# Root-mean-square statistics of the mixer tiles moved from float32 matmuls to split float32r matmuls, with the buffers, signals and ordering that this needs

A Trainium2 kernel in raw Bass, reviewed for correctness before it was run.

## The reference

~~~python
import jax
import jax.numpy as jnp
from jax import lax
import numpy as np
D_MODEL = 1024
BATCH = 1
SEQ = 512
DEPTH = 2
N_META = 16
BLOCK = 128
EPS = 1e-6
FOX_HEADS = 8
FOX_HEAD_DIM = 64
MLA_HEADS = 8
MLA_Q_RANK = 256
MLA_KV_RANK = 128
MLA_NOPE_DIM = 64
MLA_ROPE_DIM = 32
MLA_V_DIM = 64
ROPE_THETA = 10000.0
SWA_Q_HEADS = 8
SWA_KV_HEADS = 2
SWA_HEAD_DIM = 64
WINDOW = 128
N_BRANCH = 3
BRANCH_WIDTH = FOX_HEADS * FOX_HEAD_DIM
D_FF = 2816
CONV_WIDTH = 3
IN_SPLITS = (FOX_HEADS * FOX_HEAD_DIM, FOX_HEADS * FOX_HEAD_DIM, FOX_HEADS * FOX_HEAD_DIM, FOX_HEADS,
             MLA_Q_RANK, MLA_KV_RANK, MLA_ROPE_DIM,
             SWA_Q_HEADS * SWA_HEAD_DIM, SWA_KV_HEADS * SWA_HEAD_DIM, SWA_KV_HEADS * SWA_HEAD_DIM,
             N_BRANCH * D_MODEL)
IN_WIDTH = sum(IN_SPLITS)
kernel_name = 'hybrid_fox_mla_swa_convffn'
def rms_norm(x, g):
    xf = x.astype(jnp.float32)
    y = xf * lax.rsqrt(jnp.mean(xf * xf, axis=-1, keepdims=True) + EPS)
    return (y * g.astype(jnp.float32)).astype(x.dtype)
def rope(x, pos):
    half = x.shape[-1] // 2
    freqs = ROPE_THETA ** (-jnp.arange(half, dtype=jnp.float32) / half)
    ang = pos.astype(jnp.float32)[:, None] * freqs[None, :]
    cos = jnp.cos(ang)[:, None, :]
    sin = jnp.sin(ang)[:, None, :]
    xf = x.astype(jnp.float32)
    x1, x2 = xf[..., :half], xf[..., half:]
    return jnp.concatenate([x1 * cos - x2 * sin, x2 * cos + x1 * sin], axis=-1).astype(x.dtype)
def alibi_slopes(n_heads):
    return jnp.exp2(-8.0 * jnp.arange(1, n_heads + 1, dtype=jnp.float32) / n_heads)
def causal_block_attention(q, k, v, log_decay=None):
    B, L, H, dk = q.shape
    M = N_META
    nb = (L - M) // BLOCK
    scale = dk ** -0.5
    pos = jnp.arange(L)
    def attend(qb, qpos, kk, vv, kpos, qdec=None, kdec=None):
        s = jnp.einsum('bqhd,bkhd->bhqk', qb, kk, preferred_element_type=jnp.float32) * scale
        if qdec is not None:
            s = s + jnp.swapaxes(qdec, 1, 2)[..., :, None] - jnp.swapaxes(kdec, 1, 2)[..., None, :]
        s = jnp.where(kpos[None, :] <= qpos[:, None], s, -jnp.inf)
        p = jax.nn.softmax(s, axis=-1).astype(vv.dtype)
        return jnp.einsum('bhqk,bkhd->bqhd', p, vv)
    qb = q[:, M:].reshape(B, nb, BLOCK, H, dk).swapaxes(0, 1)
    posb = pos[M:].reshape(nb, BLOCK)
    if log_decay is not None:
        meta = attend(q[:, :M], pos[:M], k[:, :M], v[:, :M], pos[:M], log_decay[:, :M], log_decay[:, :M])
        decb = log_decay[:, M:].reshape(B, nb, BLOCK, H).swapaxes(0, 1)
        real = lax.map(lambda a: attend(a[0], a[1], k, v, pos, a[2], log_decay), (qb, posb, decb))
    else:
        meta = attend(q[:, :M], pos[:M], k[:, :M], v[:, :M], pos[:M])
        real = lax.map(lambda a: attend(a[0], a[1], k, v, pos), (qb, posb))
    real = real.swapaxes(0, 1).reshape(B, L - M, H, v.shape[-1])
    return jnp.concatenate([meta, real], axis=1)
def sliding_window_attention(q, k, v, sinks, slopes):
    B, L, Hq, d = q.shape
    Hkv = k.shape[2]
    G = Hq // Hkv
    M = N_META
    nb = (L - M) // BLOCK
    scale = d ** -0.5
    q = q.reshape(B, L, Hkv, G, d)
    sinks = sinks.astype(jnp.float32).reshape(Hkv, G)
    slopes = slopes.reshape(Hkv, G, 1, 1)
    def attend(qq, kk, vv, valid, dist):
        s = jnp.einsum('...qhgd,...khd->...hgqk', qq, kk, preferred_element_type=jnp.float32) * scale - slopes * dist
        s = jnp.where(valid, s, -jnp.inf)
        sink = jnp.broadcast_to(sinks[:, :, None, None], s.shape[:-1] + (1,))
        p = jax.nn.softmax(jnp.concatenate([s, sink], axis=-1), axis=-1)[..., :-1].astype(vv.dtype)
        return jnp.einsum('...hgqk,...khd->...qhgd', p, vv)
    mpos = jnp.arange(M)
    mdist = (mpos[:, None] - mpos[None, :]).astype(jnp.float32)
    meta = attend(q[:, :M], k[:, :M], v[:, :M], mdist >= 0, mdist)
    def band(t):
        tr = t[:, M:].reshape(B, nb, BLOCK, Hkv, d)
        prev = jnp.concatenate([jnp.zeros_like(tr[:, :1]), tr[:, :-1]], axis=1)
        meta_t = jnp.broadcast_to(t[:, None, :M], (B, nb, M, Hkv, d))
        return jnp.concatenate([meta_t, prev, tr], axis=2)
    blk = jnp.arange(nb)
    qpos = M + blk[:, None] * BLOCK + jnp.arange(BLOCK)[None, :]
    band_pos = M + (blk[:, None] - 1) * BLOCK + jnp.arange(2 * BLOCK)[None, :]
    band_dist = qpos[:, :, None] - band_pos[:, None, :]
    band_ok = (band_pos[:, None, :] >= M) & (band_dist >= 0) & (band_dist < WINDOW)
    meta_dist = qpos[:, :, None] - mpos[None, None, :]
    valid = jnp.concatenate([jnp.ones((nb, BLOCK, M), dtype=bool), band_ok], axis=-1)
    dist = jnp.concatenate([meta_dist, band_dist], axis=-1).astype(jnp.float32)
    qr = q[:, M:].reshape(B, nb, BLOCK, Hkv, G, d)
    real = attend(qr, band(k), band(v), valid[:, None, None], dist[:, None, None])
    return jnp.concatenate([meta.reshape(B, M, Hq, d), real.reshape(B, L - M, Hq, d)], axis=1)
def mixer_block(h, norm1_g, w_in, fox_forget_b, fox_q_g, fox_k_g, mla_q_a_g, mla_w_q_up, mla_kv_a_g,
                mla_w_kv_up, mla_q_g, mla_k_g, swa_q_g, swa_k_g, swa_sinks, w_branch, w_o):
    B, L, _ = h.shape
    pos = jnp.arange(L)
    xn = rms_norm(h, norm1_g)
    proj = xn @ w_in
    offsets = [int(o) for o in np.cumsum(IN_SPLITS)[:-1]]
    fq, fk, fv, ff, cq, ckv, krope, sq, sk, sv, gates = jnp.split(proj, offsets, axis=-1)
    fq = rms_norm(fq.reshape(B, L, FOX_HEADS, FOX_HEAD_DIM), fox_q_g)
    fk = rms_norm(fk.reshape(B, L, FOX_HEADS, FOX_HEAD_DIM), fox_k_g)
    fv = fv.reshape(B, L, FOX_HEADS, FOX_HEAD_DIM)
    log_decay = jnp.cumsum(jax.nn.log_sigmoid((ff + fox_forget_b).astype(jnp.float32)), axis=1)
    out_a = causal_block_attention(fq, fk, fv, log_decay)
    q = (rms_norm(cq, mla_q_a_g) @ mla_w_q_up).reshape(B, L, MLA_HEADS, MLA_NOPE_DIM + MLA_ROPE_DIM)
    q = rms_norm(q, mla_q_g)
    q = jnp.concatenate([q[..., :MLA_NOPE_DIM], rope(q[..., MLA_NOPE_DIM:], pos)], axis=-1)
    kv = (rms_norm(ckv, mla_kv_a_g) @ mla_w_kv_up).reshape(B, L, MLA_HEADS, MLA_NOPE_DIM + MLA_V_DIM)
    k_nope, v_mla = kv[..., :MLA_NOPE_DIM], kv[..., MLA_NOPE_DIM:]
    k = jnp.concatenate([k_nope, jnp.broadcast_to(krope[:, :, None, :], (B, L, MLA_HEADS, MLA_ROPE_DIM))], axis=-1)
    k = rms_norm(k, mla_k_g)
    k = jnp.concatenate([k[..., :MLA_NOPE_DIM], rope(k[..., MLA_NOPE_DIM:], pos)], axis=-1)
    out_b = causal_block_attention(q, k, v_mla)
    sq = rms_norm(sq.reshape(B, L, SWA_Q_HEADS, SWA_HEAD_DIM), swa_q_g)
    sk = rms_norm(sk.reshape(B, L, SWA_KV_HEADS, SWA_HEAD_DIM), swa_k_g)
    sv = sv.reshape(B, L, SWA_KV_HEADS, SWA_HEAD_DIM)
    out_c = sliding_window_attention(sq, sk, sv, swa_sinks, alibi_slopes(SWA_Q_HEADS))
    branches = jnp.stack([out_a.reshape(B, L, BRANCH_WIDTH), out_b.reshape(B, L, BRANCH_WIDTH),
                          out_c.reshape(B, L, BRANCH_WIDTH)], axis=2)
    g = jax.nn.sigmoid(gates.reshape(B, L, N_BRANCH, D_MODEL))
    y = jnp.einsum('blnc,ncd->blnd', branches, w_branch)
    merged = jnp.sum(g * y, axis=2)
    return h + merged @ w_o
def conv_ffn(h, norm2_g, w_up, conv_w, conv_b, w_down):
    L = h.shape[1]
    u = rms_norm(h, norm2_g) @ w_up
    up = jnp.pad(u, ((0, 0), (CONV_WIDTH - 1, 0), (0, 0)))
    c = conv_b
    for i in range(CONV_WIDTH):
        c = c + conv_w[i] * up[:, i:i + L]
    gate, val = jnp.split(c, 2, axis=-1)
    return h + (jax.nn.silu(gate) * val) @ w_down
def setup_inputs(seed: int = 0) -> dict:
    key = jax.random.key(seed)
    ks = jax.random.split(key, 23)
    f32 = jnp.float32
    nrm = lambda k, shape, s: jax.random.normal(k, shape, f32) * s
    gain = lambda k, shape: 1.0 + 0.1 * jax.random.normal(k, shape, f32)
    return {
        'x': nrm(ks[0], (BATCH, SEQ, D_MODEL), 1.0),
        'meta_tokens': nrm(ks[1], (N_META, D_MODEL), 1.0),
        'norm1_g': gain(ks[2], (DEPTH, D_MODEL)),
        'w_in': nrm(ks[3], (DEPTH, D_MODEL, IN_WIDTH), D_MODEL ** -0.5),
        'fox_forget_b': 3.0 + 0.1 * jax.random.normal(ks[4], (DEPTH, FOX_HEADS), f32),
        'fox_q_g': gain(ks[5], (DEPTH, FOX_HEAD_DIM)),
        'fox_k_g': gain(ks[6], (DEPTH, FOX_HEAD_DIM)),
        'mla_q_a_g': gain(ks[7], (DEPTH, MLA_Q_RANK)),
        'mla_w_q_up': nrm(ks[8], (DEPTH, MLA_Q_RANK, MLA_HEADS * (MLA_NOPE_DIM + MLA_ROPE_DIM)), MLA_Q_RANK ** -0.5),
        'mla_kv_a_g': gain(ks[9], (DEPTH, MLA_KV_RANK)),
        'mla_w_kv_up': nrm(ks[10], (DEPTH, MLA_KV_RANK, MLA_HEADS * (MLA_NOPE_DIM + MLA_V_DIM)), MLA_KV_RANK ** -0.5),
        'mla_q_g': gain(ks[11], (DEPTH, MLA_NOPE_DIM + MLA_ROPE_DIM)),
        'mla_k_g': gain(ks[12], (DEPTH, MLA_NOPE_DIM + MLA_ROPE_DIM)),
        'swa_q_g': gain(ks[13], (DEPTH, SWA_HEAD_DIM)),
        'swa_k_g': gain(ks[14], (DEPTH, SWA_HEAD_DIM)),
        'swa_sinks': nrm(ks[15], (DEPTH, SWA_Q_HEADS), 0.5),
        'w_branch': nrm(ks[16], (DEPTH, N_BRANCH, BRANCH_WIDTH, D_MODEL), BRANCH_WIDTH ** -0.5),
        'w_o': nrm(ks[17], (DEPTH, D_MODEL, D_MODEL), D_MODEL ** -0.5),
        'norm2_g': gain(ks[18], (DEPTH, D_MODEL)),
        'ffn_w_up': nrm(ks[19], (DEPTH, D_MODEL, 2 * D_FF), D_MODEL ** -0.5),
        'ffn_conv_w': nrm(ks[20], (DEPTH, CONV_WIDTH, 2 * D_FF), CONV_WIDTH ** -0.5),
        'ffn_conv_b': nrm(ks[21], (DEPTH, 2 * D_FF), 0.02),
        'ffn_w_down': nrm(ks[22], (DEPTH, D_FF, D_MODEL), D_FF ** -0.5),
    }
def reference(x, meta_tokens, norm1_g, w_in, fox_forget_b, fox_q_g, fox_k_g, mla_q_a_g, mla_w_q_up,
              mla_kv_a_g, mla_w_kv_up, mla_q_g, mla_k_g, swa_q_g, swa_k_g, swa_sinks, w_branch, w_o,
              norm2_g, ffn_w_up, ffn_conv_w, ffn_conv_b, ffn_w_down):
    B = x.shape[0]
    meta = jnp.broadcast_to(meta_tokens[None].astype(x.dtype), (B, N_META, x.shape[-1]))
    h = jnp.concatenate([meta, x], axis=1)
    for l in range(DEPTH):
        h = mixer_block(h, norm1_g[l], w_in[l], fox_forget_b[l], fox_q_g[l], fox_k_g[l], mla_q_a_g[l],
                        mla_w_q_up[l], mla_kv_a_g[l], mla_w_kv_up[l], mla_q_g[l], mla_k_g[l], swa_q_g[l],
                        swa_k_g[l], swa_sinks[l], w_branch[l], w_o[l])
        h = conv_ffn(h, norm2_g[l], ffn_w_up[l], ffn_conv_w[l], ffn_conv_b[l], ffn_w_down[l])
    return h[:, N_META:]
_drawn_inputs = setup_inputs
def setup_inputs(seed=0):
    import zlib
    import numpy as np
    out = dict(_drawn_inputs(seed))
    spreads = {}
    factors = {'fox_forget_b': 31.056,
     'mla_q_a_g': 4.684,
     'mla_kv_a_g': 2.97,
     'mla_q_g': 4.521,
     'mla_k_g': 4.714,
     'swa_q_g': 2.956,
     'swa_k_g': 2.999,
     'swa_sinks': 26.602,
     'ffn_conv_b': 2.684,
     'fox_k_g': 3.095}
    for name, (base, spread) in spreads.items():
        noise = np.random.default_rng([zlib.crc32(name.encode()), seed]).standard_normal(out[name].shape)
        drawn = base * np.exp(spread * noise) if base else spread * noise
        out[name] = jnp.asarray(drawn.astype(out[name].dtype))
    for name, factor in factors.items():
        out[name] = (out[name] * factor).astype(out[name].dtype)
    return out
~~~

## The kernel before

This version passed the check below.

Parts that the change does not touch are left out, as marked.

~~~python
import concourse.bass as bass
import numpy as np
from concourse import mybir
F32 = mybir.dt.float32
F32R = mybir.dt.float32r
ALU = mybir.AluOpType
ACT = mybir.ActivationFunctionType
P = 128
D = 1024
DEPTH = 2
SEQ = 512
META = 16
T = META + SEQ
TH = T // 2
TK = T + 2
KD = D // P
HEADS = 8
HD = 64
ROPE = 32
MQ = HD + ROPE
D_FF = 2816
FT = D_FF // P
EPS = 1e-6
NEG = -1.0e30
BIG = 3.0e38
PAIRS = HEADS // 2
FOX, MLA, SWA = range(3)
JOBS = [(FOX, p) for p in range(PAIRS)] + [(SWA, p) for p in range(PAIRS)] + [(MLA, p) for p in range(PAIRS)]
FIRST_JOB = {FOX: 0, SWA: PAIRS, MLA: 2 * PAIRS}
BLK = 8
CW = BLK * P
RAW, SPLIT = 4, 3
AHEAD = 2
OT_RING = 6
G_RING = 4
PT_RING = 3
OFF = np.cumsum([0, 512, 512, 512, 8, 256, 128, 32, 512, 128, 128])
O_FQ, O_FK, O_FV, O_FF, O_CQ, O_CKV, O_KR, O_SQ, O_SK, O_SV, O_GATE = (int(v) for v in OFF)
PC_N1, PC_N2 = 0, 8
PC_FQ, PC_FK, PC_QA, PC_KVA, PC_MQ, PC_MK, PC_SQ, PC_SK, PC_MKN = 16, 17, 18, 20, 21, 22, 23, 24, 25
GAINS = 26
PC_FB = 26
PC_SINK = 27
PC_SB = 35
PC_CW = 43
PC_CB = PC_CW + 3 * 2 * FT
PC_ALL = PC_CB + 2 * FT
WIDE = 528
SWM = META + 2 * P
T0 = 240
CC_ID = 0
CC_ONE = CC_ID + P
CC_PAIR = CC_ONE + P
CC_GF = CC_PAIR + P
CC_ZERO = CC_GF + GAINS
CC_FIRST = CC_ZERO + 1
CC_CS = CC_FIRST
CC_WIDE = CC_CS + T
CC_SWM = CC_WIDE + WIDE
CC_TRI = CC_SWM + SWM
CC_BAND = CC_TRI + P
CC_T0 = CC_BAND + 2 * P
CC_MET = CC_T0 + T0
CC_METS = CC_MET + 2 * META
CC_ALL = CC_METS + 2 * META
MEAN_OF = {"fq": HD, "fk": HD, "sq": HD, "sk": HD, "cq": 2 * P, "ckv": P, "mq": MQ, "mk": MQ}
NORMED = ("fq", "fk", "sq", "sk", "cq", "ckv", "mq", "mk")
BLOCKS = {"ff": KD, "fq": KD, "fk": KD, "fv": KD, "cq": KD, "ckv": KD, "sq": KD, "sk": KD, "sv": KD,
          "mq": 2, "mk": 1, "mv": 1, "g": KD, "y": PAIRS}
G_STORED_IN_H = {4: 0, 5: 1, 6: 4, 7: 5}
Y_LAST = [4, 5, 6, 7, 0, 1, 2, 3]
STAT_LAG, NORM_LAG = 2, 4
BEGIN = [58, 90, 121, 157, 194, 222, 250, 280, 314, 350, 387, 421]
ORDER = ("fk0 fv0 fq1 gF0 fk1 fk2 fv1 fq2 gF1 fk3 fv2 fq3 gF2 sq0 gF3 sk fv3 gF4 sv sq1 gF5 sq2 gF6 gF7 cq0 cq1 sq3 yF0 yF1 yF2 yF3 ckv yF4 mq0 yF5 mv0 yF6 mq1 yF7 mk0 gS0 gS1 mv1 mq2 gS2 mq3 gS3 mk1 yS0 yS1 gS4 mq4 gS5 mq5 yS2 yS3 mk2 gS6 mv2 mq6 gS7 yS4 yS5 mq7 yS6 mk3 gM2 yS7 mv3 gM4 gM1 gM6 gM5 gM7 gM0 gM3")
M_LEAD, M_STEP, NT_LEAD = 25, 1.8, 5
ST_HEAD, PV_LAG, ST_END = 7, 2, 13
ZEROS = 10
LAG = {("dve", "layer stat"): 1, ("dve", "M"): 1, ("dve", "MM"): 1, ("act", "O"): -1, ("pool", "high"): -1, ("act", "head copy"): 1, ("dve", "STM"): -1}
# ... lines 79 to 124 left out
class Signal:
    def __init__(self, nc, name, counts):
        self.sem = nc.alloc_semaphore(name)
# ... lines 128 to 145 left out
def mixer_plan():
# ... lines 147 to 178 left out
    raws = 0
    for t in tiles:
        if t.kind in NORMED:
            t.raw = raws % 3
            raws += 2 if t.kind == "mq" else 1
    normed = 0
    for t in tiles:
        e = end[t.i]
        put(e, 0, "done", t)
        if t.kind in NORMED:
            t.n = normed
            normed += 1
            if t.kind == "cq":
                if t.m == 0:
                    continue
                t.joint = tiles[t.i - 1]
            put(e + STAT_LAG, 3, "stat", t)
            at = e + NORM_LAG
            job = {"fq": 0, "fk": 0, "sq": PAIRS, "mk": 2 * PAIRS}.get(t.kind)
            job = t.m + job if job is not None else 2 * PAIRS + t.m // 2 if t.kind == "mq" else None
            if job is not None and job >= 2:
                at = max(at, BEGIN[job - 2] + ST_END)
            put(at, 6, "newton", t)
            put(at + 1, 6, "norm", t, 0)
            if t.kind in ("cq", "mk"):
                put(at + 2, 6, "norm", t, 1)
            if t.kind == "mq":
                put(e + 1, 6, "turn", t)
            put(at + 2, 7, "high", t)
# ... lines 208 to 214 left out
        if t.kind == "ff":
            put(e, -1, "layer stat", True)
            put(e - 6, -1, "layer stat", False)
            put(e + 6, 1, "decay", t)
            put(e + 9, 7, "decay2", t)
# ... lines 220 to 226 left out
            put(4, 9, "zero values")
            put(e + 2, 9, "zero low")
    for i, pairs in ((end_of["g", (FOX, 3)], ((FOX, 0), (FOX, 2))), (end_of["g", (FOX, 7)], ((FOX, 4), (FOX, 6))),
                     (end_of["g", (SWA, 3)], ((SWA, 0), (SWA, 2))), (end_of["g", (SWA, 7)], ((SWA, 4), (SWA, 6))),
# ... lines 231 to 315 left out
PLAN = weight_plan(mixer_plan()["order"])
CHUNKS = DEPTH * len(PLAN) // BLK
assert len(PLAN) % BLK == 0
def build(nc, W, H, PRM, CST, POS, OUT, SCR, counts):
    plan = mixer_plan()
    tiles, order = plan["tiles"], plan["order"]
    LB = len(PLAN)
    at = [(nc.sbuf_base + 63) // 64 * 64]
    def sb(name, shape, dt=F32, offset=None):
        size = int(np.prod(shape[1:])) * 4
        if offset is None:
# ... lines 327 to 337 left out
    yk = sb("yk", [P, 2, 2, TK], F32R)
    h = sb("h", [P, KD, T], offset=h_at)
    assert h_at + KD * T * 4 <= at[0]
    act_at = at[0]
    xq = sb("xq", [P, 2, 2, T], F32R)
    xk = sb("xk", [P, 2, 2, TK], F32R)
    mh = sb("mh", [P, KD, T], F32R, offset=act_at)
    assert act_at + KD * T * 4 <= at[0]
    ml_at = at[0]
    lat_at = at[0]
    lath = sb("lath", [P, 3, T], F32R)
    latl = sb("latl", [P, 3, T], F32R)
    nd = sb("nd", [P, 2, T], F32R, offset=lat_at)
    krt = sb("krt", [P, T], offset=lat_at + 2 * T * 4)
    teps = sb("teps", [P, T], offset=lat_at + 5 * T * 4)
    vx = sb("vx", [P, 2, 5, 3 * HD])
    ml = sb("ml", [P, KD, T], F32R, offset=ml_at)
    assert ml_at + KD * T * 4 <= at[0]
    oth = sb("oth", [P, OT_RING, T], F32R)
# ... lines 357 to 360 left out
    gq = sb("gq", [P, T])
    gsb_at = at[0]
    gsb = sb("gsb", [P, G_RING, T])
    skh = sb("skh", [P, T], F32R, offset=gsb_at)
    skl = sb("skl", [P, T], F32R, offset=gsb_at + T * 4)
    mixer_end = at[0]
    at[0] = act_at
    ah = sb("ah", [P, FT, T], F32R)
    al = sb("al", [P, FT, T], F32R)
    assert at[0] <= mixer_end
    at[0] = mixer_end
    rawt = sb("rawt", [P, 3, T])
    sq = sb("sq", [P, 2, T])
    ssum = sb("ssum", [P, T])
    rstd = sb("rstd", [P, T])
    square = sb("square", [P, T])
    late_at = at[0]
    q32 = sb("q32", [P, 2, T])
    oraw = sb("oraw", [P, T])
    osum = sb("osum", [P, T])
    hsum = sb("hsum", [P, T])
    cg = sb("cg", [P, 2, T], offset=late_at)
    cv = sb("cv", [P, 2, T], offset=late_at + 2 * T * 4)
    lrstd = hsum
    tmp, hsq = rawt, sq
    vt = sb("vt", [P, TK])
    extra = sb("extra", [P, TK])
    cst = sb("cst", [P, CC_ALL])
    prm = sb("prm", [P, DEPTH, PC_ALL])
    gain = sb("gain", [P, DEPTH, GAINS])
    nsink = sb("nsink", [P, DEPTH, HEADS])
    nmx = sb("nmx", [P, PAIRS, HD])
    nmm = sb("nmm", [P, P])
    nma = sb("nma", [P, 2, 1])
    ptm = sb("ptm", [P, 2, META])
    epsb = sb("epsb", [P, 1])
    unit = sb("unit", [P, 2])
    assert at[0] <= nc.sbuf_usable_end, (at[0], nc.sbuf_usable_end)
    ps = [nc.alloc_psum_tensor(f"ps{i}", [P, 1024], F32) for i in range(4)]
    banks = [ps[2][:, 0:512], ps[2][:, 512:1024], ps[3][:, 0:512]]
    heads_out = ps[3][:, 512:1024]
    ident = cst[:, CC_ID:CC_ID + P]
    ones = cst[:, CC_ONE:CC_ONE + P]
    pair = cst[:, CC_PAIR:CC_PAIR + P]
    cs = cst[:, CC_CS:CC_CS + T]
    CENTRE = 512 - TH
    SLOTS = (2, 3, 0, 1)
    DN_SLOTS = (2, 3, 0, 1, 0, 1, 2, 3)
    def full(slot):
        return ps[slot][:, CENTRE:CENTRE + T]
    def half(slot, j):
        return ps[slot][:, CENTRE + j * TH:CENTRE + (j + 1) * TH]
    signals = []
    def S(name):
        s = Signal(nc, name, counts)
        signals.append(s)
        return s
    s_first = nc.alloc_semaphore("first_constants_loaded")
    s_cst = nc.alloc_semaphore("constants_loaded")
    s_prm = nc.alloc_semaphore("params_loaded")
    s_hin = [nc.alloc_semaphore(f"input_loaded{i}") for i in range(KD // 2)]
    s_out = nc.alloc_semaphore("output_stored")
    s_raw = [nc.alloc_semaphore(f"chunk_loaded{i}") for i in range(RAW)]
    s_hi = nc.alloc_semaphore("chunk_high_part")
    s_lo = nc.alloc_semaphore("chunk_split")
    s_start = nc.alloc_semaphore("chunk_started")
    ready_made = S("small_tiles_ready")
    tile_ready = S("tile_ready")
    residual_updated = S("residual_updated")
    residual_squared = S("residual_squared")
    sum_ready = S("sum_squares_ready")
    scaled = S("input_scaled")
    high_ready = S("high_part_ready")
    low_ready = S("low_part_ready")
    copied = S("tile_copied")
    squared = S("tile_squared")
    stat_ready = S("statistic_ready")
    guess_ready = S("rsqrt_guess_ready")
    stat_copied = S("statistic_copied")
    layer_scale = S("layer_scale_ready")
    values_scaled = S("values_scaled")
    raw_taken = S("tile_scaled_down")
    query_turned = S("query_turned")
    rope_copied = S("rope_key_copied")
    rope_scaled = S("rope_key_scaled")
    key_filled = S("key_filled")
    gate_taken = S("gate_copied")
    values_tail = S("values_tail_transposed")
    values_ended = S("values_tail_placed")
# ... lines 450 to 568 left out
    ST_ITEMS = [(e, t) for e in range(2) for t in range(5)]
# ... lines 570 to 600 left out
    with block as blk:
        @blk.sync
        def _(sp):
# ... lines 604 to 613 left out
            for k in range(0, KD, 2):
                sp.dma_start(h[:, k:k + 2, :], H[:, k:k + 2, :]).then_inc(s_hin[k // 2], 16)
                if k == 0:
                    sp.dma_start(cst[:, 0:CC_FIRST], CST[:, 0:CC_FIRST]).then_inc(s_first, 16)
                    load(0)
            load(1)
            sp.dma_start(cst[:, CC_FIRST:CC_ALL], CST[:, CC_FIRST:CC_ALL]).then_inc(s_cst, 16)
            sp.dma_start(extra[0:2, :], POS[0, :, :]).then_inc(s_cst, 16)
            for n in range(2, RAW - 1):
                load(n)
            for l in range(DEPTH):
# ... lines 625 to 646 left out
                last = len(JOBS) - 1
                sp.wait_ge(scores_ready.sem, scores_ready.at(l, last, 1, 4))
                if l > 0:
                    sp.wait_ge(spilled.sem, spilled.at(l - 1))
# ... lines 651 to 665 left out
        def _(pool):
# ... lines 667 to 699 left out
            nc.gpsimd.memset(unit[:, 0:1], 0.0)
            nc.gpsimd.memset(unit[:, 1:2], 1.0).then_inc(pool_step.sem, pool_step.tick(("unit",)))
            began["last"] = (pool_step.sem, pool_step.n)
            for n in range(ZEROS):
# ... lines 704 to 708 left out
            for l in range(DEPTH):
                n_blocks = 0
                for s in plan["pool"]:
# ... lines 712 to 775 left out
                    elif s[0] == "high":
                        t = s[1]
                        if t.kind in ("fq", "sq"):
                            j = FIRST_JOB[SWA if t.kind == "sq" else FOX] + t.m
                            i = j % 2
                            for e in range(2):
# ... lines 782 to 784 left out
                                nc.gpsimd.tensor_tensor(yq[own, i, e, :], q32[own, t.n % 2, :],
                                                        xq[own, i, e, :].bitcast(F32), ALU.subtract).then_inc(
                                    query_low.sem, query_low.tick((l, j, e)))
                                began["last"] = (query_low.sem, query_low.n)
                        elif t.kind == "fk":
                            j = t.m
                            i = j % 2
                            for e in range(2):
# ... lines 793 to 795 left out
                                nc.gpsimd.tensor_tensor(yk[other, i, e, 1:T + 1], q32[own, t.n % 2, :],
                                                        xk[own, i, e, 1:T + 1].bitcast(F32), ALU.subtract).then_inc(
                                    key_low.sem, key_low.tick((l, j, e)))
                                began["last"] = (key_low.sem, key_low.n)
                        elif t.kind == "sk":
                            pool.wait_ge(key_high.sem, key_high.at(l, "sk"))
                            settled()
                            nc.gpsimd.tensor_tensor(skl[:, :], q32[:, t.n % 2, :], skh[:, :].bitcast(F32),
                                                    ALU.subtract).then_inc(key_low.sem, key_low.tick((l, "sk")))
                            began["last"] = (key_low.sem, key_low.n)
                        elif t.kind == "cq":
                            for k in range(2):
                                pool.wait_ge(latent_high.sem, latent_high.at(l, "lat", k))
                                settled()
                                nc.gpsimd.tensor_tensor(latl[:, k, :], q32[:, k, :], lath[:, k, :].bitcast(F32),
                                                        ALU.subtract).then_inc(
                                    latent_ready.sem, latent_ready.tick((l, k)))
                                began["last"] = (latent_ready.sem, latent_ready.n)
                        elif t.kind == "ckv":
                            pool.wait_ge(latent_high.sem, latent_high.at(l, "lat", 2))
                            settled()
                            nc.gpsimd.tensor_tensor(latl[:, 2, :], q32[:, 0, :], lath[:, 2, :].bitcast(F32),
                                                    ALU.subtract).then_inc(
                                latent_ready.sem, latent_ready.tick((l, 2)))
                            began["last"] = (latent_ready.sem, latent_ready.n)
                        elif t.kind == "mq":
# ... lines 822 to 824 left out
                            nc.gpsimd.tensor_tensor(yq[0:MQ, j % 2, e, :], q32[0:MQ, t.n % 2, :],
                                                    xq[0:MQ, j % 2, e, :].bitcast(F32), ALU.subtract).then_inc(
                                query_low.sem, query_low.tick((l, j, e)))
                            began["last"] = (query_low.sem, query_low.n)
                        elif t.kind == "mk":
                            j = FIRST_JOB[MLA] + t.m
                            for e in range(2):
                                pool.wait_ge(key_high.sem, key_high.at(l, j, e))
                                settled()
                                nc.gpsimd.tensor_tensor(yk[0:MQ, j % 2, e, 1:T + 1], q32[0:MQ, e, :],
                                                        xk[0:MQ, j % 2, e, 1:T + 1].bitcast(F32),
                                                        ALU.subtract).then_inc(
                                    key_low.sem, key_low.tick((l, j, e)))
                                began["last"] = (key_low.sem, key_low.n)
                    elif s[0] == "head copy":
                        j = s[1]
                        pool.wait_ge(heads_high.sem, heads_high.at(l, j))
                        settled()
                        nc.gpsimd.tensor_tensor(otl[:, ot_at(j), :], oraw[:, :], oth[:, ot_at(j), :].bitcast(F32),
                                                ALU.subtract).then_inc(heads_low.sem, heads_low.tick((l, j)))
                        began["last"] = (heads_low.sem, heads_low.n)
                for n_blocks in range(len(order), LB):
                    advance(l, n_blocks)
        @blk.scalar
        def _(act):
# ... lines 850 to 857 left out
                ins.then_inc(act_step.sem, act_step.tick(("a", act_step.n)))
                act.wait_ge(act_step.sem, act_step.n)
            def guess_root(n, bias):
                follows(nc.scalar.activation(square[:, :], ssum[:, :], ACT.Ln, scale=1.0 / n, bias=bias))
                follows(nc.scalar.activation(rstd[:, :], square[:, :], ACT.Exp, scale=-0.5))
                return nc.scalar.activation(square[:, :], rstd[:, :], ACT.Square)
            def rsqrt_guess(key, slot, n):
                act.wait_ge(stat_ready.sem, stat_ready.at(*key))
                copy(ssum[:, :], full(slot)).then_inc(stat_copied.sem, stat_copied.tick(key))
                act.wait_ge(stat_copied.sem, stat_copied.at(*key))
                return guess_root(n, epsb[:, 0:1])
            act.dma_start(prm[:, :, :], PRM[:, :, :]).then_inc(s_prm, 16)
            def high_input(l, k):
                act.wait_ge(scaled.sem, scaled.at(l, "n1", k))
                copy(xh[:, k, :], tmp[:, k % 2, :]).then_inc(high_ready.sem, high_ready.tick((l, "n1", k)))
            for k in range(KD):
                high_input(0, k)
                if k >= 2:
                    act.wait_ge(stat_ready.sem, stat_ready.at(0, "part", k - 2))
                nc.scalar.activation(hsq[:, k % 2, :], h[:, k, :], ACT.Square).then_inc(
                    residual_squared.sem, residual_squared.tick((-1, "dn", k)))
            act.wait_ge(ready_made.sem, ready_made.at())
            for l in range(DEPTH):
                for s in plan["act"]:
                    if s[0] == "layer stat":
                        if s[1] != (l == 0):
                            continue
                        logarithms()
                        rsqrt_guess((l, "n1"), 2, D).then_inc(guess_ready.sem, guess_ready.tick((l, "n1")))
                    elif s[0] == "done":
                        t = s[1]
                        if t.kind in NORMED:
                            act.wait_ge(tile_ready.sem, tile_ready.at(l, t.i))
                            if t.n >= 2:
                                act.wait_ge(stat_ready.sem, stat_ready.at(l, "sq", t.n - 2))
                            if t.kind == "mq":
                                nc.scalar.activation(sq[0:MQ, t.n % 2, :], full(t.slot)[0:MQ, :],
                                                     ACT.Square).then_inc(squared.sem, squared.tick((l, t.i)))
                            else:
                                for before in raw_before[t.i]:
                                    act.wait_ge(raw_taken.sem, raw_taken.at(l, before))
                                copy(rawt[:, t.raw, :], full(t.slot)).then_inc(copied.sem, copied.tick((l, t.i)))
                                nc.scalar.activation(sq[:, t.n % 2, :], full(t.slot),
                                                     ACT.Square).then_inc(squared.sem, squared.tick((l, t.i)))
                        elif t.kind == "mv":
                            act.wait_ge(tile_ready.sem, tile_ready.at(l, t.i))
                            n = value_sets.index(f"{t.kind}{t.m}")
                            if n > 0:
                                act.wait_ge(values_tail.sem, values_tail.at(l, n - 1))
                            copy(vt[:, 1:T + 1], full(t.slot)).then_inc(
                                values_copied.sem, values_copied.tick((l, t.kind, t.m)))
                    elif s[0] == "stat":
                        t = s[1]
                        n = MEAN_OF[t.kind]
                        logarithms()
                        if stat_before[t.i] is not None:
                            act.wait_ge(raw_taken.sem, raw_taken.at(l, stat_before[t.i]))
                        else:
                            act.wait_ge(layer_scale.sem, layer_scale.at(l))
                        if t.kind in ("mq", "mk"):
                            ins = rsqrt_guess((l, t.i), t.slot, n)
                        else:
# ... lines 920 to 1013 left out
                    elif s[0] == "rope":
                        act.wait_ge(rope_scaled.sem, rope_scaled.at(l))
                        nc.scalar.activation(krr[ROPE:HD, :], krt[HD:MQ, :], ACT.Square).then_inc(
                            rope_squared.sem, rope_squared.tick((l,)))
                    elif s[0] in ("VT", "VE"):
# ... lines 1019 to 1107 left out
                def square_residual(which, k):
                    act.wait_ge(residual_updated.sem, residual_updated.at(l, which, k))
                    if k >= 2:
                        act.wait_ge(sum_ready.sem, sum_ready.at(l, which, k - 2))
                    nc.scalar.activation(hsq[:, k % 2, :], h[:, k, :], ACT.Square).then_inc(
                        residual_squared.sem, residual_squared.tick((l, which, k)))
                for k in range(KD):
# ... lines 1115 to 1121 left out
                for f in range(FT):
                    for side, dst in ((0, cg), (1, cv)):
# ... lines 1124 to 1126 left out
                        cw = PC_CW + 3 * m
                        nc.scalar.activation(dst[:, f % 2, :], full(SLOTS[t % 4]), ACT.Identity,
                                             scale=prm[:, l, cw + 2:cw + 3],
                                             bias=prm[:, l, PC_CB + m:PC_CB + m + 1]).then_inc(
# ... lines 1131 to 1143 left out
        def _(pe):
            def weights(n):
# ... lines 1146 to 1149 left out
                return wh[c % SPLIT][:, a:a + P], wl[:, c % RAW, a:a + P]
            def gemm(n, slot, x_hi, x_lo, first, last, skip=0):
                a_hi, a_lo = weights(n)
                parts = [(half(slot, 0)[:, skip:TH], slice(skip, TH)), (half(slot, 1), slice(TH, T))]
                for j, (out, sl) in enumerate(parts):
                    a = nc.tensor.matmul(out, a_hi, x_hi[:, sl], start=first, stop=False)
                    if n % BLK == 0 and j == 0:
                        a.then_inc(s_start, 1)
                    nc.tensor.matmul(out, a_hi, x_lo[:, sl], start=False, stop=False)
                for out, sl in parts:
                    ins = nc.tensor.matmul(out, a_lo, x_hi[:, sl], start=False, stop=last)
                return ins
            def stat(slot, rhs, lhs, first=True, last=True):
                for j in range(2):
                    ins = nc.tensor.matmul(half(slot, j), lhs, rhs[:, j * TH:(j + 1) * TH], start=first, stop=last)
                return ins
            def first_stat(k):
                if k == 0:
                    pe.wait_ge(s_first, 16)
                pe.wait_ge(residual_squared.sem, residual_squared.at(-1, "dn", k))
                ins = stat(2, hsq[:, k % 2, :], ones, k == 0, k == KD - 1)
                ins.then_inc(stat_ready.sem, stat_ready.tick((0, "part", k)))
                if k == KD - 1:
                    stat_ready.marks[(0, "n1")] = stat_ready.n
            def bank_free(l, place):
                for name, key in place["before"]:
                    pe.wait_ge(by_name[name].sem, by_name[name].at(l, *key))
            for l in range(DEPTH):
                two_before = META - 2 if l == DEPTH - 1 else 0
                real = META if l == DEPTH - 1 else 0
                n_blocks = 0
                seen = set()
                for s in plan["pe"]:
                    if s[0] == "block":
# ... lines 1184 to 1189 left out
                        if t.kind == "ff":
                            if l == 0:
                                first_stat(k)
                            pe.wait_ge(low_ready.sem, low_ready.at(l, "n1", k))
                        if t.kind == "mq":
                            pe.wait_ge(latent_ready.sem, latent_ready.at(l, k))
                            x_hi, x_lo = lath[:, k, :], latl[:, k, :]
# ... lines 1197 to 1207 left out
                        ins = gemm(l * LB + n_blocks, t.slot, x_hi, x_lo, k == 0, k == t.nk - 1,
                                   two_before if t.kind in ("g", "y") else 0)
                        n_blocks += 1
                        if k == t.nk - 1:
                            ins.then_inc(tile_ready.sem, tile_ready.tick((l, t.i)))
                    elif s[0] == "layer stat":
                        if l == 0 or s[1]:
                            continue
                        pe.wait_ge(sum_ready.sem, sum_ready.at(l - 1, "dn", KD - 1))
                        stat(2, hsum[:, :], ones).then_inc(stat_ready.sem, stat_ready.tick((l, "n1")))
                    elif s[0] == "stat":
                        t = s[1]
                        pe.wait_ge(squared.sem, squared.at(l, t.i))
                        if t.kind == "mq":
                            pe.wait_ge(query_turned.sem, query_turned.at(l, t.i))
                        if t.kind == "cq":
                            stat(t.slot, sq[:, (t.n - 1) % 2, :], ones, True, False)
                            ins = stat(t.slot, sq[:, t.n % 2, :], ones, False, True)
                        elif t.kind == "mk":
                            if t.m == 0:
                                pe.wait_ge(rope_squared.sem, rope_squared.at(l))
                            stat(t.slot, sq[:, t.n % 2, :], pair, True, False)
                            ins = stat(t.slot, krr[ROPE:HD, :], ones[ROPE:HD, :], False, True)
                        elif t.kind == "mq":
                            ins = stat(t.slot, sq[0:MQ, t.n % 2, :], ones[0:MQ, :])
                        elif t.kind == "ckv":
                            ins = stat(t.slot, sq[:, t.n % 2, :], ones)
                        else:
                            ins = stat(t.slot, sq[:, t.n % 2, :], pair)
                        ins.then_inc(stat_ready.sem, stat_ready.tick((l, t.i)))
                        stat_ready.marks[(l, "sq", t.n)] = stat_ready.n
                        if t.kind == "cq":
                            stat_ready.marks[(l, "sq", t.n - 1)] = stat_ready.n
                    elif s[0] in ("VT", "VE"):
                        t, second, place = s[1], s[2], s[3]
                        ready = values_copied if t.kind == "mv" else values_scaled
                        pe.wait_ge(ready.sem, ready.at(l, t.kind, t.m))
                        pe.wait_ge(zeroed.sem, zeroed.at(l, "values"))
                        bank_free(l, place)
                        bank = banks[place["bank"]]
                        c0 = 0 if t.kind == "sv" else 1
# ... lines 1249 to 1259 left out
                    elif s[0] in ("M", "MM"):
# ... lines 1261 to 1266 left out
                        if s[0] == "MM":
                            for e in range(2):
                                rows = rows_of(br, e)[0]
                                ins = nc.tensor.matmul(bank[0:META, 32 * e:32 * e + META], xq[rows, i, e, 0:META],
                                                       xk[rows, i, e, 1:1 + META], start=True, stop=True)
                            ins.then_inc(scores_made.sem, scores_made.tick((l, j, 1, "0")))
                        else:
# ... lines 1274 to 1408 left out
                for t in range(2 * FT):
# ... lines 1410 to 1423 left out
                    if t == 0:
                        pe.wait_ge(sum_ready.sem, sum_ready.at(l, "wo", KD - 1))
                        pe.wait_ge(residual_updated.sem, residual_updated.at(l, "wo", KD - 1))
                        stat(1, hsum[:, :], ones).then_inc(stat_ready.sem, stat_ready.tick((l, "n2")))
                for m in range(KD):
                    slot = DN_SLOTS[m]
# ... lines 1430 to 1442 left out
        def _(dve):
# ... lines 1444 to 1454 left out
            def step(ins, *key):
                ins.then_inc(dve_step.sem, dve_step.tick(key))
                dve.wait_ge(dve_step.sem, dve_step.at(*key))
            def newton(l, name, n, has_eps=False, out=rstd):
                dve.wait_ge(guess_ready.sem, guess_ready.at(l, name))
                if has_eps:
# ... lines 1461 to 1474 left out
            def low_input(l, k):
                dve.wait_ge(high_ready.sem, high_ready.at(l, "n1", k))
                nc.vector.tensor_tensor(xl[:, k, :], tmp[:, k % 2, :], xh[:, k, :].bitcast(F32),
                                        ALU.subtract).then_inc(low_ready.sem, low_ready.tick((l, "n1", k)))
            def sum_square(l, which, k):
                dve.wait_ge(residual_squared.sem, residual_squared.at(l, which, k))
# ... lines 1481 to 1508 left out
            for k in range(KD + 1):
# ... lines 1510 to 1517 left out
                if k > 0:
                    low_input(0, k - 1)
            dve.wait_ge(s_first, 16)
            for l in range(DEPTH):
                nc.vector.tensor_tensor(gain[:, l, :], prm[:, l, 0:GAINS], cst[:, CC_GF:CC_GF + GAINS], ALU.mult)
# ... lines 1523 to 1525 left out
            for l in range(DEPTH):
                n_blocks = 0
                for s in plan["dve"]:
# ... lines 1529 to 1547 left out
                    elif s[0] == "done":
# ... lines 1549 to 1580 left out
                        elif t.kind == "mq":
                            dve.wait_ge(squared.sem, squared.at(l, t.i))
                            main, turned = rawt[:, t.raw, :], rawt[:, (t.raw + 1) % 3, :]
                            nc.vector.tensor_tensor(main[0:MQ, :], src[0:MQ, :], gq[0:MQ, :], ALU.mult)
# ... lines 1585 to 1608 left out
                    elif s[0] == "decay2":
                        if l == 0:
                            dve.wait_ge(s_cst, 32)
                        fm, fl = osum[32:32 + HEADS, :], oraw[32:32 + HEADS, :]
                        fs, nld = oraw[0:HEADS, :], osum[0:HEADS, :]
                        dve.wait_ge(decay_log1p.sem, decay_log1p.at(l))
                        step(nc.vector.tensor_tensor(fs, fl, fm, ALU.subtract), l, "decay", 0)
                        step(nc.vector.tensor_tensor_scan(nld, cs[0:HEADS, :], fs, 0.0, ALU.mult, ALU.add),
                             l, "decay", 1)
                        step(nc.vector.tensor_copy(nd[0:HEADS, 0, :], nld), l, "decay", 3)
                        nc.vector.tensor_tensor(nd[0:HEADS, 1, :], nld, nd[0:HEADS, 0, :].bitcast(F32),
                                                ALU.subtract).then_inc(decay_ready.sem, decay_ready.tick((l,)))
                    elif s[0] == "turn":
                        t = s[1]
                        main, turned = rawt[:, t.raw, :], rawt[:, (t.raw + 1) % 3, :]
                        dve.wait_ge(query_turned.sem, query_turned.at(l, t.i))
                        nc.vector.tensor_tensor(main[HD:MQ, :], main[HD:MQ, :], turned[HD:MQ, :], ALU.add).then_inc(
                            dve_step.sem, dve_step.tick((l, "turned", t.m)))
                    elif s[0] == "newton":
                        t = s[1]
                        newton(l, t.i, MEAN_OF[t.kind], has_eps=t.kind not in ("mq", "mk"))
                        low_parts_taken(l, t)
                    elif s[0] == "norm":
                        t, part = s[1], s[2]
                        here = q32[:, t.n % 2, :]
                        src = rawt[:, t.raw, :]
                        done = t.i
                        if t.kind in ("fq", "sq", "fk", "sk"):
                            col = {"fq": PC_FQ, "sq": PC_SQ, "fk": PC_FK, "sk": PC_SK}[t.kind]
                            ins = nc.vector.scalar_tensor_tensor(out=here, in0=src, scalar=gain[:, l, col:col + 1],
                                                                 in1=rstd[:, :], op0=ALU.mult, op1=ALU.mult)
# ... lines 1640 to 1646 left out
                        elif t.kind == "ckv":
                            ins = nc.vector.scalar_tensor_tensor(
                                out=q32[:, 0, :], in0=src, scalar=gain[:, l, PC_KVA:PC_KVA + 1],
                                in1=rstd[:, :], op0=ALU.mult, op1=ALU.mult)
                        elif t.kind == "mq":
                            dve.wait_ge(dve_step.sem, dve_step.at(l, "turned", t.m))
                            ins = nc.vector.tensor_tensor(here[0:MQ, :], src[0:MQ, :], rstd[0:MQ, :], ALU.mult)
# ... lines 1654 to 1723 left out
                    elif s[0] == "ST":
# ... lines 1725 to 1733 left out
                        dve.wait_ge(scores_ready.sem, scores_ready.at(l, j, e, t))
                        nc.vector.tensor_tensor(sc, sc, cst[0:nk, a:a + n], ALU.add).then_inc(
                            scores_masked.sem, scores_masked.tick((l, j, e, t)))
                    elif s[0] == "recip":
# ... lines 1738 to 1749 left out
                for d in Y_LAST:
                    dve.wait_ge(merged_high.sem, merged_high.at(l, d))
                    nc.vector.tensor_tensor(ml[:, d, :], merged[:, d, :], mh[:, d, :].bitcast(F32),
                                            ALU.subtract).then_inc(merged_low.sem, merged_low.tick((l, d)))
                def residual(which, k, slot, scalar):
                    dve.wait_ge(tile_ready.sem, tile_ready.at(l, which, k))
# ... lines 1756 to 1763 left out
                for m in range(KD):
# ... lines 1765 to 1772 left out
                    nc.vector.tensor_tensor(xl[:, m, :], tmp[:, m % 2, :], xh[:, m, :].bitcast(F32),
                                            ALU.subtract).then_inc(low_ready.sem, low_ready.tick((l, "n2", m)))
                for f in range(FT):
                    for side, dst in ((0, cg), (1, cv)):
# ... lines 1777 to 1801 left out
                    nc.vector.tensor_tensor(al[:, f, :], cv[:, f % 2, :], ah[:, f, :].bitcast(F32),
                                            ALU.subtract).then_inc(act_low.sem, act_low.tick((l, f)))
                for m in range(KD):
                    advance_by(FT)
# ... lines 1806 to 1812 left out
def pack_weights(inp):
# ... lines 1814 to 1852 left out
    W = np.zeros((CHUNKS, P, CW), np.float32)
# ... lines 1854 to 1885 left out
def kernel(**inputs):
# ... lines 1887 to 1897 left out
    def program(counts):
        nc = bacc.Bacc("TRN2", target_bir_lowering=False, num_devices=1, dynamic_dma_scratch_size=2048)
        args = [nc.dram_tensor(n, a.shape, F32, kind="ExternalInput").ap() for n, a in arrays.items()]
        args.append(nc.dram_tensor("out", (P, KD, SEQ), F32, kind="ExternalOutput").ap())
        args.append(nc.dram_tensor("residual", (P, KD, T), F32, kind="Internal").ap())
# ... lines 1903 to 1910 left out
~~~

## The change

The per-head and latent sums of squares in the mixer were float32 matmuls against `ones` and `pair`. The change rounds each square to float32r (`sqh`), has VectorE subtract that from the full square to get a low part in place (`sql` over `sq`), and accumulates both parts with float32r matmuls against `ones_r` and `pair_r`. The two constant matrices are rewritten in place as float32r by one ScalarE copy at the start. Three small buffers are merged into `unit` to help make room for `sqh`, and ScalarE now squares a tile before copying it, so that VectorE can start on the low part early.

~~~diff
--- before.py
+++ after.py
@@ -187,8 +187,9 @@
         put(e, 0, "done", t)
         if t.kind in NORMED:
             t.n = normed
             normed += 1
+            put(e + 1, 1, "square low", t)
             if t.kind == "cq":
                 if t.m == 0:
                     continue
                 t.joint = tiles[t.i - 1]
@@ -369,9 +370,12 @@
     al = sb("al", [P, FT, T], F32R)
     assert at[0] <= mixer_end
     at[0] = mixer_end
     rawt = sb("rawt", [P, 3, T])
+    sq_at = at[0]
     sq = sb("sq", [P, 2, T])
+    sql = sb("sql", [P, 2, T], F32R, offset=sq_at)
+    sqh = sb("sqh", [P, 2, T], F32R)
     ssum = sb("ssum", [P, T])
     rstd = sb("rstd", [P, T])
     square = sb("square", [P, T])
     late_at = at[0]
@@ -384,25 +388,28 @@
     lrstd = hsum
     tmp, hsq = rawt, sq
     vt = sb("vt", [P, TK])
     extra = sb("extra", [P, TK])
+    cst_at = at[0]
     cst = sb("cst", [P, CC_ALL])
+    sums = sb("sums", [P, 2 * P], F32R, offset=cst_at + CC_ONE * 4)
     prm = sb("prm", [P, DEPTH, PC_ALL])
     gain = sb("gain", [P, DEPTH, GAINS])
     nsink = sb("nsink", [P, DEPTH, HEADS])
     nmx = sb("nmx", [P, PAIRS, HD])
     nmm = sb("nmm", [P, P])
-    nma = sb("nma", [P, 2, 1])
     ptm = sb("ptm", [P, 2, META])
-    epsb = sb("epsb", [P, 1])
-    unit = sb("unit", [P, 2])
+    unit = sb("unit", [P, 5])
+    epsb = unit[:, 2:3]
+    nma = unit[:, 3:5].rearrange("p (e c) -> p e c", c=1)
     assert at[0] <= nc.sbuf_usable_end, (at[0], nc.sbuf_usable_end)
     ps = [nc.alloc_psum_tensor(f"ps{i}", [P, 1024], F32) for i in range(4)]
     banks = [ps[2][:, 0:512], ps[2][:, 512:1024], ps[3][:, 0:512]]
     heads_out = ps[3][:, 512:1024]
     ident = cst[:, CC_ID:CC_ID + P]
     ones = cst[:, CC_ONE:CC_ONE + P]
     pair = cst[:, CC_PAIR:CC_PAIR + P]
+    ones_r, pair_r = sums[:, 0:P], sums[:, P:2 * P]
     cs = cst[:, CC_CS:CC_CS + T]
     CENTRE = 512 - TH
     SLOTS = (2, 3, 0, 1)
     DN_SLOTS = (2, 3, 0, 1, 0, 1, 2, 3)
@@ -433,8 +440,10 @@
     high_ready = S("high_part_ready")
     low_ready = S("low_part_ready")
     copied = S("tile_copied")
     squared = S("tile_squared")
+    square_low = S("square_low_part")
+    sums_ready = S("sums_ready")
     stat_ready = S("statistic_ready")
     guess_ready = S("rsqrt_guess_ready")
     stat_copied = S("statistic_copied")
     layer_scale = S("layer_scale_ready")
@@ -866,8 +875,10 @@
                 copy(ssum[:, :], full(slot)).then_inc(stat_copied.sem, stat_copied.tick(key))
                 act.wait_ge(stat_copied.sem, stat_copied.at(*key))
                 return guess_root(n, epsb[:, 0:1])
             act.dma_start(prm[:, :, :], PRM[:, :, :]).then_inc(s_prm, 16)
+            act.wait_ge(s_first, 16)
+            copy(sums[:, :], cst[:, CC_ONE:CC_ONE + 2 * P]).then_inc(sums_ready.sem, sums_ready.tick(()))
             def high_input(l, k):
                 act.wait_ge(scaled.sem, scaled.at(l, "n1", k))
                 copy(xh[:, k, :], tmp[:, k % 2, :]).then_inc(high_ready.sem, high_ready.tick((l, "n1", k)))
             for k in range(KD):
@@ -890,16 +901,18 @@
                             act.wait_ge(tile_ready.sem, tile_ready.at(l, t.i))
                             if t.n >= 2:
                                 act.wait_ge(stat_ready.sem, stat_ready.at(l, "sq", t.n - 2))
                             if t.kind == "mq":
+                                nc.scalar.activation(sqh[0:MQ, t.n % 2, :], full(t.slot)[0:MQ, :], ACT.Square)
                                 nc.scalar.activation(sq[0:MQ, t.n % 2, :], full(t.slot)[0:MQ, :],
                                                      ACT.Square).then_inc(squared.sem, squared.tick((l, t.i)))
                             else:
+                                nc.scalar.activation(sqh[:, t.n % 2, :], full(t.slot), ACT.Square)
+                                nc.scalar.activation(sq[:, t.n % 2, :], full(t.slot),
+                                                     ACT.Square).then_inc(squared.sem, squared.tick((l, t.i)))
                                 for before in raw_before[t.i]:
                                     act.wait_ge(raw_taken.sem, raw_taken.at(l, before))
                                 copy(rawt[:, t.raw, :], full(t.slot)).then_inc(copied.sem, copied.tick((l, t.i)))
-                                nc.scalar.activation(sq[:, t.n % 2, :], full(t.slot),
-                                                     ACT.Square).then_inc(squared.sem, squared.tick((l, t.i)))
                         elif t.kind == "mv":
                             act.wait_ge(tile_ready.sem, tile_ready.at(l, t.i))
                             n = value_sets.index(f"{t.kind}{t.m}")
                             if n > 0:
@@ -1162,11 +1175,14 @@
             def stat(slot, rhs, lhs, first=True, last=True):
                 for j in range(2):
                     ins = nc.tensor.matmul(half(slot, j), lhs, rhs[:, j * TH:(j + 1) * TH], start=first, stop=last)
                 return ins
+            def stat_both(slot, i, lhs, rows, first=True, last=True):
+                stat(slot, sqh[0:rows, i, :], lhs[0:rows, :], first, False)
+                return stat(slot, sql[0:rows, i, :], lhs[0:rows, :], False, last)
             def first_stat(k):
                 if k == 0:
-                    pe.wait_ge(s_first, 16)
+                    pe.wait_ge(sums_ready.sem, sums_ready.at())
                 pe.wait_ge(residual_squared.sem, residual_squared.at(-1, "dn", k))
                 ins = stat(2, hsq[:, k % 2, :], ones, k == 0, k == KD - 1)
                 ins.then_inc(stat_ready.sem, stat_ready.tick((0, "part", k)))
                 if k == KD - 1:
@@ -1216,25 +1232,27 @@
                         pe.wait_ge(sum_ready.sem, sum_ready.at(l - 1, "dn", KD - 1))
                         stat(2, hsum[:, :], ones).then_inc(stat_ready.sem, stat_ready.tick((l, "n1")))
                     elif s[0] == "stat":
                         t = s[1]
-                        pe.wait_ge(squared.sem, squared.at(l, t.i))
-                        if t.kind == "mq":
+                        pe.wait_ge(square_low.sem, square_low.at(l, t.i))
+                        if t.kind != "mq":
+                            pe.wait_ge(copied.sem, copied.at(l, t.i))
+                        else:
                             pe.wait_ge(query_turned.sem, query_turned.at(l, t.i))
                         if t.kind == "cq":
-                            stat(t.slot, sq[:, (t.n - 1) % 2, :], ones, True, False)
-                            ins = stat(t.slot, sq[:, t.n % 2, :], ones, False, True)
+                            stat_both(t.slot, (t.n - 1) % 2, ones_r, P, True, False)
+                            ins = stat_both(t.slot, t.n % 2, ones_r, P, False, True)
                         elif t.kind == "mk":
                             if t.m == 0:
                                 pe.wait_ge(rope_squared.sem, rope_squared.at(l))
-                            stat(t.slot, sq[:, t.n % 2, :], pair, True, False)
+                            stat_both(t.slot, t.n % 2, pair_r, P, True, False)
                             ins = stat(t.slot, krr[ROPE:HD, :], ones[ROPE:HD, :], False, True)
                         elif t.kind == "mq":
-                            ins = stat(t.slot, sq[0:MQ, t.n % 2, :], ones[0:MQ, :])
+                            ins = stat_both(t.slot, t.n % 2, ones_r, MQ)
                         elif t.kind == "ckv":
-                            ins = stat(t.slot, sq[:, t.n % 2, :], ones)
+                            ins = stat_both(t.slot, t.n % 2, ones_r, P)
                         else:
-                            ins = stat(t.slot, sq[:, t.n % 2, :], pair)
+                            ins = stat_both(t.slot, t.n % 2, pair_r, P)
                         ins.then_inc(stat_ready.sem, stat_ready.tick((l, t.i)))
                         stat_ready.marks[(l, "sq", t.n)] = stat_ready.n
                         if t.kind == "cq":
                             stat_ready.marks[(l, "sq", t.n - 1)] = stat_ready.n
@@ -1617,8 +1635,15 @@
                              l, "decay", 1)
                         step(nc.vector.tensor_copy(nd[0:HEADS, 0, :], nld), l, "decay", 3)
                         nc.vector.tensor_tensor(nd[0:HEADS, 1, :], nld, nd[0:HEADS, 0, :].bitcast(F32),
                                                 ALU.subtract).then_inc(decay_ready.sem, decay_ready.tick((l,)))
+                    elif s[0] == "square low":
+                        t = s[1]
+                        rows = MQ if t.kind == "mq" else P
+                        dve.wait_ge(squared.sem, squared.at(l, t.i))
+                        nc.vector.tensor_tensor(sql[0:rows, t.n % 2, :], sq[0:rows, t.n % 2, :],
+                                                sqh[0:rows, t.n % 2, :].bitcast(F32), ALU.subtract).then_inc(
+                            square_low.sem, square_low.tick((l, t.i)))
                     elif s[0] == "turn":
                         t = s[1]
                         main, turned = rawt[:, t.raw, :], rawt[:, (t.raw + 1) % 3, :]
                         dve.wait_ge(query_turned.sem, query_turned.at(l, t.i))
~~~

## The check

The check is the build for the chip, then a run in the instruction-level simulator with its race detector on. The run must end, and the outputs must be finite and agree with the reference within bounds. The ways it can end:

A. it passes
B. a data race: two accesses to the same memory (SBUF, PSUM or DRAM) that nothing orders, a PSUM bank conflict among them
C. a semaphore race: a wait that different increments can meet, or an increment or clear that is not ordered with a wait and can change what the wait sees
D. deadlock or hang: instructions wait on each other for ever, whether the build finds the cycle, the simulator stops, or the run times out
E. NaN or inf turns up in an output or on the way
F. wrong values: finite, but they differ from the reference by more than the check allows
G. a read of memory that was never written or still holds another tile's data, or an access out of bounds
H. the build refuses the kernel: no space, an operand or instruction that the hardware rules do not allow, or a check of the builder such as low-precision accumulation
I. the chip stops the program with an error

## The review, before the run

**PSUM tile slot: the place that deserves the least trust.** `stat_both(t.slot, ...)` overwrites the tile it measures. ScalarE now reads the tile three times: `sqh`, `sq` (ticks `squared`), then the copy to `rawt` (ticks `copied`). Before, `squared` was the last read; now `copied` is.

- PE waits on `square_low` and, outside `mq`, on `copied.at(l, t.i)`, so the statistic cannot overtake the copy.
- For `mq` there is no copy. VectorE's PSUM read follows `squared`, and PE waits on `query_turned`.
- `cq0` has no statistic of its own, so its slot is released by some other wait in code left out. If that wait is `squared`, the copy is no longer covered by it.
- Assuming `ff` and `fq0` precede the listed order, `cq0` ends at block 216 and `sq3` would reuse its slot at 224. Job 5 begins at 222, so PE may wait on later ScalarE work before then and cover the copy. The shown code does not settle this.

**`sq`/`sql`/`sqh` reuse.** Slot `t.n % 2` is rewritten only after `stat_ready.at(l, "sq", t.n - 2)`. PE reached that point after `square_low`, so both PE's and VectorE's uses are finished. `cq0` is marked by `cq1`'s statistic, and in-order VectorE makes `square_low(cq1)` cover `cq0`. For `t.n < 2`, `tile_ready` follows all earlier PE work, including `first_stat` on `hsq` and the layer statistic that waits on `sum_ready`. Safe.

**In-place subtraction.** `sql` and `sq` have the same offset, shape and element size. One elementwise instruction reads and writes the same places. `squared` sits on the second activation, so it also covers `sqh`.

**Constants.** ScalarE waits for `s_first`, copies 0/1 values in place (exact in float32r) and ticks `sums_ready` once with key `()`. PE waits on it before `first_stat`, its first use of `ones`. `gain` reads `CC_GF`, outside the rewritten columns. The address holds if `cst_at = at[0]` is already aligned, as the rounded starting value of `at` suggests.

**Deadlock.** The new edges run from ScalarE "done" at (e, 0) to VectorE "square low" at (e+1, 1) to PE "stat" at (e+2, 3).

- An attention step that VectorE takes one unit early, such as `STM`, precedes "square low" only if its nominal position is below (e+2, 1). If PE keys the same step the same way, it runs it before the statistic, so no cycle closes.
- The `raw_taken` wait could block ScalarE before the next tile's squares. `sq2` is normalised late, at 207+1 because of `BEGIN[4] + ST_END`, yet its raw slot is next used by `sq3` at 232. `ckv` at 256 needs `cq0`, normalised at 229. `mk0` to `mk3` (278, 316, 353, 387) need norms at 267, 302, 339 and 369. All are earlier.

**Accumulation.** Hi starts with `first`, lo continues, and `last` goes only to the final part. `cq` chains four passes and `mk` ends with the float32 rope rows. Each 264-column half lies in its own bank, so no start flag clears a neighbour.

**Dtypes and numerics.** Both float32r operands come from instructions that write float32r. Hi plus lo keeps nearly float32 precision, and products with 1.0 are exact. All T columns are written. The `mq` path uses 96 rows throughout.

**Space.** `sqh` costs 4224 bytes per partition. Merging `nma`, `epsb` and `unit` returns only alignment padding, so the budget looks tight; the final assert decides. The new `unit` columns are disjoint, and `nma` keeps its `[P, 2, 1]` shape. A hidden use of all of `unit` would see five columns.

A 0.64, B 0.16, C 0.01, D 0.06, E 0.01, F 0.03, G 0.01, H 0.07, I 0.01

Forecast: A.

## The result

The version read memory that it had not written, or went out of bounds.

~~~text
RuntimeError: Attempt to read data for sbuf tensor cst_95 (id: 52) accessed memory that's potentially conflicting with
  - sums_96 (line 330, 
~~~

## The repair

A later version passed the same check. Against the failing version:

~~~diff
--- before.py
+++ after.py
@@ -400,21 +400,20 @@
     ptm = sb("ptm", [P, 2, META])
     unit = sb("unit", [P, 5])
     epsb = unit[:, 2:3]
     nma = unit[:, 3:5].rearrange("p (e c) -> p e c", c=1)
     assert at[0] <= nc.sbuf_usable_end, (at[0], nc.sbuf_usable_end)
     ps = [nc.alloc_psum_tensor(f"ps{i}", [P, 1024], F32) for i in range(4)]
     banks = [ps[2][:, 0:512], ps[2][:, 512:1024], ps[3][:, 0:512]]
     heads_out = ps[3][:, 512:1024]
     ident = cst[:, CC_ID:CC_ID + P]
-    ones = cst[:, CC_ONE:CC_ONE + P]
-    pair = cst[:, CC_PAIR:CC_PAIR + P]
     ones_r, pair_r = sums[:, 0:P], sums[:, P:2 * P]
+    ones = ones_r.bitcast(F32)
     cs = cst[:, CC_CS:CC_CS + T]
     CENTRE = 512 - TH
     SLOTS = (2, 3, 0, 1)
     DN_SLOTS = (2, 3, 0, 1, 0, 1, 2, 3)
     def full(slot):
         return ps[slot][:, CENTRE:CENTRE + T]
     def half(slot, j):
         return ps[slot][:, CENTRE + j * TH:CENTRE + (j + 1) * TH]
     signals = []
~~~

## Why

**The fault.** Two tensors are declared over the same bytes, and bytes written through one are then read through the other.

`sums = sb("sums", [P, 2 * P], F32R, offset=cst_at + CC_ONE * 4)` lies inside `cst`. With `P` = 128, `CC_ONE` is 128, `CC_PAIR` is 256 and `CC_GF` is 384. So, if `sb` (most of its body is left out) places `cst` at `cst_at`, `sums` covers columns 128 to 383 of `cst`, which are the ones matrix and the pair matrix.

The order of events is this:

1. SP loads `cst[:, 0:CC_FIRST]` and raises `s_first`. The bytes were last written through `cst`.
2. ScalarE waits for `s_first` and runs `copy(sums[:, :], cst[:, CC_ONE:CC_ONE + 2 * P])`. It reads through `cst` while that is still allowed, and it writes through `sums`. From then on columns 128 to 383 count as data of `sums`.
3. PE waits on `sums_ready`, and `first_stat` runs `stat(2, hsq[:, k % 2, :], ones, k == 0, k == KD - 1)`. But `ones` is still `cst[:, CC_ONE:CC_ONE + P]`, columns 128 to 255 under the old name.

The simulator refuses a read through `cst` of bytes that `sums` wrote last. This is what the message says: a read for `cst_95` meets memory that conflicts with `sums_96`.

The change moved the tile statistics to `ones_r` and `pair_r`. It left several float32 matmuls on `ones`: `first_stat`, both `stat(..., hsum[:, :], ones)` calls and the `krr` rows of `mk`. Each of them follows the rewrite, so each would be refused in turn. In the code shown, the `first_stat` call with `k == 0` in the first layer is the earliest.

**The repair.** `ones = ones_r.bitcast(F32)` removes the fault. The remaining float32 matmuls then read the same address with the same dtype, but through the tensor that wrote the bytes last.

Deleting `pair = ...` is cleanup. Every use in the printed code had already become `pair_r`, and the repaired version passes without the name. Moving the definition of `ones` below `ones_r` only makes the name available.

The repair leaves the ScalarE copy in place, so that copy's own read of `cst` was not the refused one. It also leaves `ident` and `cs` on `cst`. They lie outside columns 128 to 383, so overlapping declarations alone are not refused. The overlay of `sql` on `sq` also survives.

The repair moves no byte and adds no wait. It satisfies the check by making the reader's name agree with the writer's. As far as the code shows, no wrong value was being read, because `sums_ready` already ordered the copy before the matmuls.

**What is not settled.** The message is cut before it names the reading instruction, so `first_stat` as the first reader is inferred from the code. The failing run stopped at this read and tested nothing later. The later version that passed supports the rest of the change.

## On a chip

Only the checker objects, as far as the code shows: both names give the same address, and `sums_ready` orders the ScalarE copy before the matmuls, so a chip would read the rewritten constants through either name. This rests on the code, and on the repaired version agreeing with the reference in the simulator while using those same bytes as float32; no run on a chip is shown.

## The review in hindsight

The gap is in the "Constants" paragraph, whose sentence on the order is right as far as it goes: "PE waits on it before `first_stat`, its first use of `ones`." It checked the order, the values and the address, and took the place as safe. It did not ask through which tensor `ones` reads once the bytes have been written through `sums`, and G received 0.01.

Three printed lines would have shown it: the `offset=` of `sums`, the copy into `sums`, and the unchanged `ones = cst[:, CC_ONE:CC_ONE + P]`, still passed to `stat` in `first_stat`.

The other new overlay passes the same test: `sq` is written again through `sq` before VectorE reads it, and PE reads those bytes as `sql`. Comparing the two overlays would have singled out `ones`. The review instead gave its least trust to the PSUM slot and the release of `cq0`, and the passing repair leaves both unchanged.

## What to carry to other kernels

When a change lays a second tensor over part of an existing one and writes through the new name, list every later read of those bytes under the old name. The simulator can refuse such a read, as it did this matmul operand, even when a semaphore orders it and the bytes are right. Read through the tensor that wrote last, with a bitcast where another dtype is needed, or rewrite the bytes through the old name first. This settles the name alone: the order of the accesses, and whether the rounded values still serve the float32 readers, need their own check. In-place conversion of constants deserves this check in particular, because users that were not converted keep the old name.
